# A change to a kernel

A Trainium2 kernel in raw Bass. Each change is traced through the code before it is run; then its result is given, and at the end why.

## The inputs

From the reference program:

~~~python
D_MODEL = 1024
BATCH = 1
SEQ = 512
DEPTH = 2
DEC_BATCH = 8
DEC_SEQ = 8
PAST_LEN = 4096
PAGE_SIZE = 128
N_MIXERS = 2
N_HGRN_LAYERS = (DEPTH + 1) // 2
N_S5_LAYERS = DEPTH // 2
HGRN_HEAD_DIM = 128
HGRN_HEADS = D_MODEL // HGRN_HEAD_DIM
HGRN_CHUNK = 32
S5_GROUP_CH = 16
S5_GROUPS = D_MODEL // S5_GROUP_CH
S5_STATE = 64
S5_DT_MIN = 1e-3
S5_DT_MAX = 1e-1
D_FF = 2816
MACARON_SCALE = 0.5
EPS = 1e-6
GATE_FLOOR = 1e-30
kernel_name = "hgrn2_s5_macaron_hybrid_step"
_drawn_inputs = setup_inputs
def setup_inputs(seed: int = 0) -> dict:
    key = jax.random.key(seed)
    ks = iter(jax.random.split(key, 32))
    f32 = jnp.float32
    def nrm(shape, scale):
        return jax.random.normal(next(ks), shape, f32) * scale
    def gain(shape):
        return 1.0 + nrm(shape, 0.02)
    D, F = D_MODEL, D_FF
    G, GC, P = S5_GROUPS, S5_GROUP_CH, S5_STATE
    H, K = HGRN_HEADS, HGRN_HEAD_DIM
    NA, NB = N_HGRN_LAYERS, N_S5_LAYERS
    return {
        "x_prompt": nrm((BATCH, SEQ, D), 1.0),
        "x_sample": nrm((DEC_BATCH, DEC_SEQ, D), 1.0),
        "state_hgrn": nrm((NA, DEC_BATCH, H, K, K), 0.3),
        "state_s5_re": nrm((NB, DEC_BATCH, G, P), 0.1),
        "state_s5_im": nrm((NB, DEC_BATCH, G, P), 0.1),
        "ln_ffn1": gain((DEPTH, D)),
        "ffn1_w_in": nrm((DEPTH, D, 2 * F), D ** -0.5),
        "ffn1_w_out": nrm((DEPTH, F, D), F ** -0.5),
        "ln_mix": gain((DEPTH, D)),
        "ln_ffn2": gain((DEPTH, D)),
        "ffn2_w_in": nrm((DEPTH, D, 2 * F), D ** -0.5),
        "ffn2_w_out": nrm((DEPTH, F, D), F ** -0.5),
        "hgrn_lb_logits": nrm((DEPTH, D), 0.1),
        "hgrn_w_in": nrm((NA, D, 4 * D), D ** -0.5),
        "hgrn_gnorm": gain((NA, K)),
        "hgrn_w_out": nrm((NA, D, D), D ** -0.5),
        "s5_a_re": -0.5 + nrm((NB, G, P), 0.01),
        "s5_a_im": jnp.pi * jnp.arange(P, dtype=f32) + nrm((NB, G, P), 0.01),
        "s5_log_dt": jax.random.uniform(next(ks), (NB, G), f32, math.log(S5_DT_MIN), math.log(S5_DT_MAX)),
        "s5_b_re": nrm((NB, G, P, GC), (2 * GC) ** -0.5),
        "s5_b_im": nrm((NB, G, P, GC), (2 * GC) ** -0.5),
        "s5_c_re": nrm((NB, G, GC, P), (2 * P) ** -0.5),
        "s5_c_im": nrm((NB, G, GC, P), (2 * P) ** -0.5),
        "s5_d": nrm((NB, D), 1.0),
        "s5_w_glu": nrm((NB, D, 2 * D), D ** -0.5),
        "ln_final": gain((D,)),
    }
def setup_inputs(seed=0):
    import zlib
    import numpy as np
    out = dict(_drawn_inputs(seed))
    spreads = {}
    factors = {'ln_ffn1': 3.681,
     'ln_ffn2': 5.747,
     'hgrn_gnorm': 15.982,
     's5_a_re': 16.727,
     's5_c_re': 24.504,
     's5_c_im': 24.648,
     'ln_final': 7.822}
    for name, (base, spread) in spreads.items():
        noise = np.random.default_rng([zlib.crc32(name.encode()), seed]).standard_normal(out[name].shape)
        drawn = base * np.exp(spread * noise) if base else spread * noise
        out[name] = __import__('jax').numpy.asarray(drawn.astype(out[name].dtype))
    for name, factor in factors.items():
        out[name] = (out[name] * factor).astype(out[name].dtype)
    return out
~~~

## The kernel

This version passes the check below. Parts that the changes do not touch are left out, as marked.

~~~python
from contextlib import ExitStack
import concourse.bass as bass
from concourse import mybir
F32 = mybir.dt.float32
F32R = mybir.dt.float32r
I32 = mybir.dt.int32
U8 = mybir.dt.uint8
ALU = mybir.AluOpType
ACT = mybir.ActivationFunctionType
D_MODEL = 1024
SEQ = 512
DEC_BATCH = 8
# ... lines 13 to 15 left out
GROUPS = 64
GROUP_CH = 16
# ... lines 18 to 20 left out
P = 128
# ... lines 22 to 26 left out
NK = D_MODEL // P
# ... lines 28 to 34 stand in the diff
FORM_OF = (0, 1, 4, 2, 5, 3, 6)
HALVINGS = (1, 2, 4, 8, 16, 32, 64)
LEVELS = 1 + len(HALVINGS)
SAMPLE_LEVELS = 4
LIFT = 8
BLOCKS = T // LIFT
PROMPT_BLOCKS = SEQ // LIFT
ST = GROUPS // 2
ST_CT = ST // NK
# ... lines 44 to 48 left out
        self.kind, self.name, self.pairs, self.kt, self.cols = kind, name, pairs, kt, cols
        self.size = kt * cols * P
        self.pair0, self.tile0 = at["pair"], at["tile"]
# ... lines 52 to 58 left out
def phases():
    at = {"pair": 0, "tile": 0}
    out = []
    def ffn(name):
        f0 = 0
        for g, n in enumerate(FAST_GROUPS if name in FAST else F_GROUPS):
            if name in FAST:
                up = Phase("sup", (name, g), 0, NK, 2, at)
                up.units, up.v0 = n, FAST.index(name) * UNITS + f0
            else:
                up = Phase("up", (name, g), n // 2, NK, 2, at)
# ... lines 70 to 81 left out
class Chain:
    def __init__(self, eng, sem):
        self.eng, self.sem, self.base, self.n = eng, sem, 0, 0
# ... lines 85 to 92 left out
    def settle(self):
        done, self.base, self.n = self.n, self.base + self.n, 0
        return done
def build_trunk(nc, x_prompt, x_sample, state_hgrn, state_s5_re, state_s5_im, ln_ffn1, ffn1_w_in, ffn1_w_out,
# ... lines 97 to 124 left out
    eps_t = sb("eps_t", [P, 1])
    table = sb("table", [P, 1])
# ... lines 127 to 133 left out
    rho8 = sb("rho8", [P, ST])
# ... lines 135 to 207 left out
    TABLE = 4 * ST * PROMPT_BLOCKS
# ... lines 209 to 211 left out
    tab_c = sb("tab_c", [P, ST, PROMPT_BLOCKS], at=table_at)
    tab_s = sb("tab_s", [P, ST, PROMPT_BLOCKS], at=table_at + TABLE)
    tab_r = sb("tab_r", [P, ST, PROMPT_BLOCKS], at=table_at + 2 * TABLE)
    tab_t = sb("tab_t", [P, ST, PROMPT_BLOCKS // 2], at=table_at - TABLE // 2)
# ... lines 216 to 218 left out
    band = sb("band", [P, 2 * P - GROUP_CH], at=band_at)
# ... lines 220 to 277 left out
    def sem(name):
        return ctx.enter_context(nc.semaphore(name))
    with ctx:
# ... lines 281 to 300 left out
        free = [sem(f"free{s}") for s in range(2)]
# ... lines 302 to 372 left out
        band_done = sem("band_done")
# ... lines 374 to 391 left out
        a_ld = [sem(f"a_ld{b}") for b in range(2)]
        b_ld = [sem(f"b_ld{b}") for b in range(2)]
        d_ld = [sem(f"d_ld{b}") for b in range(3)]
        sum1_done = [sem(f"sum1_done{b}") for b in range(2)]
        sum3_done = [sem(f"sum3_done{b}") for b in range(2)]
# ... lines 397 to 399 left out
        prod_done = sem("prod_done")
# ... lines 401 to 406 stand in the diff
        form_ready = sem("form_ready")
        up_at, at = {}, 0
        for p in PH:
            if p.kind == "up":
# ... lines 411 to 415 left out
        x_at, at = {}, 0
        for p in PH:
            if p.fast:
                x_at[p.name] = at
# ... lines 420 to 432 stand in the diff
# ... lines 433 to 444 left out
        def spare_tile(ph, i, j, a):
# ... lines 446 to 451 stand in the diff
            return s_raw6[v % 3][:] if f == 6 else s_raw[v % 2][f // 2][:, f % 2]
# ... lines 453 to 483 left out
        def level_halves(ap, n):
            half = HALVINGS[n - 1]
# ... lines 486 to 492 left out
        def _(sp):
# ... lines 494 to 521 left out
            def load_pair(ph, i):
                for j in range(2):
# ... lines 524 to 533 left out
                    else:
                        for r in range(2):
                            k0, k1 = r * ph.kt // 2, (r + 1) * ph.kt // 2
# ... lines 537 to 552 stand in the diff
                        for s in range(2):
                            sp.wait_ge(full[s], glu_ph.tile0 + 2 * glu_ph.pairs - 1)
                near = first or after_glu
# ... lines 556 to 559 left out
                sp.dma_start(raw_of(v, 0), w[0][:, :, 0, f, :]).then_inc(a_ld[v % 2], 16)
                if v >= 3:
                    sp.wait_ge(prod_done, 7 * (v - 3) + 7)
# ... lines 563 to 574 stand in the diff
                sp.dma_start(raw_of(v, 4), w[0][:, :, 1, f, :]).then_inc(b_ld[v % 2], 16)
# ... lines 576 to 589 left out
            def spread_taps(ct):
                for t in range(LIFT):
                    at = (LIFT - 1 - t) * GROUP_CH
                    src = kz_d[ct, :, :, at:at + P].rearrange("g c q -> c g q")
                    sp.dma_start(wi_d[ct, t * GROUP_CH:(t + 1) * GROUP_CH], src).then_inc(wi_st_done, 16)
# ... lines 595 to 614 left out
            for ph in PH:
# ... lines 616 to 630 left out
                elif makes_s5:
                    for i in range(ph.pairs):
# ... lines 633 to 639 stand in the diff
                            sp.wait_ge(ssq_done, 3 * NK + 1)
# ... lines 641 to 646 left out
                elif ph.kind == "glu":
# ... lines 648 to 667 left out
                    for r, s in enumerate((re_s, im_s)):
                        v = s[0].rearrange("b g p -> b (g p)").rearrange("b (s q) -> (b s) q", q=P)
# ... lines 670 to 677 stand in the diff
                        if v < 6:
                            spread_taps(v - 2)
                        elif 8 <= v < 12:
                            spread_taps(v - 4)
# ... lines 682 to 688 stand in the diff
                        load_pair(ph, i)
                elif ph.kind == "hgrn_out":
# ... lines 691 to 694 left out
                    load_unit(0)
                    load_unit(1)
# ... lines 697 to 717 left out
        def _(pool):
            nc.gpsimd.memset(ident[:], 0.0).then_inc(begun, 1)
            nc.gpsimd.memset(ones[:], 1.0).then_inc(consts, 1)
            nc.gpsimd.memset(eps_t[:], EPS).then_inc(consts, 1)
# ... lines 722 to 731 left out
                                    pattern=[[-DEC_SEQ, DEC_BATCH]], channel_multiplier=1).then_inc(consts, 1)
# ... lines 733 to 742 stand in the diff
            act.dma_start(x_rows[:, 0:CHUNKS, 0:w], x_v[:, :, 0:w]).then_inc(x_in, 16)
            act.dma_start(x_rows[0:SAMPLE, CHUNKS, :], x_sample.rearrange("b t d -> (b t) d")).then_inc(x_in, 16)
            lam_rows = s5_a_re[0].rearrange("g p -> (g p)").rearrange("(s q) -> s q", q=P)
            act.dma_start(lam_in[0:ST, :], lam_rows).then_inc(lam_ld, 16)
            lam_rows = s5_a_im[0].rearrange("g p -> (g p)").rearrange("(s q) -> s q", q=P)
            act.dma_start(lam_in[ST:2 * ST, :], lam_rows).then_inc(lam_ld, 16)
            act.dma_start(dt_in[2 * ST:3 * ST, :], s5_log_dt[0].rearrange("(s g) -> s g", g=2)).then_inc(lam_ld, 16)
            def split(ph, j, i, prev, i_prev, k0=0):
                if prev is not None:
# ... lines 752 to 754 left out
                    elif prev.kind == "glu":
                        for s in range(2):
                            act.wait_ge(full[s], i_prev * 2 + (prev.tile0 + j + 1))
                    elif prev.cols == 2:
                        act.wait_ge(full[1], i_prev * 2 + (prev.tile0 + j + 1))
                    else:
                        act.wait_ge(full[j], i_prev + (prev.tile0 + 1))
# ... lines 762 to 778 left out
            def norm_tile(r, m, taken):
                gain, fill = NORMS[r]
                act.wait_ge(*taken)
                if r:
                    act.wait_ge(ssq_done, m + (r - 1) * NK)
                act.wait_ge(begun, 1)
                if fill is not None:
                    nc.scalar.activation(cols(h_hi, m), cols(x, m), ACT.Copy, scale=vec[:, bass.ds(m + gain, 1)])\
                        .then_inc(h_hi_done, 1)
                if r:
                    nc.scalar.activation(sq[:], cols(x, m), ACT.Square).then_inc(sq_done, 1)
                if r == len(NORMS) - 1:
# ... lines 791 to 808 stand in the diff
                nc.scalar.activation(hi_group(g), raw_group(v, g), ACT.Copy).then_inc(s_hi_done, 1)
            def form_tile(r, m, taken):
                q, (p, odd) = FORMED.index(r), divmod(m, 2)
                gain = vec[:, NORMS[r][0] + m:NORMS[r][0] + m + 1]
                act.wait_ge(*taken)
                act.wait_ge(ssq_done, m + (r - 1) * NK)
                if odd:
# ... lines 816 to 820 left out
                    nc.scalar.activation(r_odd[:, 0:2], halves(cols(x, m)), ACT.Copy, scale=gain).then_inc(raw_done, 1)
# ... lines 822 to 827 left out
                if not odd:
                    act.wait_ge(form_done, 16 * q + 4 * p + 1)
                    nc.scalar.activation(hf_hi[:, p, 0:2], r_even[:, 0:2], ACT.Copy).then_inc(form_hi_done, 1)
                elif p < KP - 1:
                    act.wait_ge(form_done, 16 * q + 4 * p + 4)
                    nc.scalar.activation(hf_hi[:, p, 2:7], r_odd[:], ACT.Copy).then_inc(form_hi_done, 1)
                else:
                    act.wait_ge(form_done, 16 * q + 4 * p + 2)
                    nc.scalar.activation(hf_hi[:, p, 2:5], r_odd[:, 0:3], ACT.Copy).then_inc(form_hi_done, 1)
                    act.wait_ge(form_done, 16 * q + 4 * p + 4)
                    nc.scalar.activation(hf_hi[:, p, 5:7], r_odd[:, 3:5], ACT.Copy).then_inc(form_hi_done, 1)
            def sup(n, ph):
                base, down_ph, was = up_at[ph.name], PH[n + 1], PH[n - 1]
                def gate_high(vl):
                    act.wait_ge(g_full, base + vl + 1)
                    nc.scalar.activation(cols(fg_hi, vl), ft_g[:], ACT.Copy).then_inc(g_hi_done, 1)
                for vl in range(ph.units):
# ... lines 845 to 849 left out
                    else:
                        act.wait_ge(form_done, 16 * (v // UNITS + 1))
                    nc.scalar.activation(fau[:, 0:HALF], bank_of(v, 0), ACT.Copy).then_inc(snap_done, 1)
# ... lines 853 to 857 left out
                    nc.scalar.activation(fe[:], bank_of(v, 2), ACT.Copy).then_inc(snap_done, 1)
# ... lines 859 to 950 left out
                def unit(i, j, last=False):
                    u = i * 2 + (base + j)
                    t = i * 2 + (ph.tile0 + j)
                    piece = ct0 is not None and not last
                    if ct0 is None or j or isinstance(i, int) and i == 0:
                        split_next(n, ph, j, i, last)
                    if piece and j == 0:
                        c_piece(i + ct0)
                    if ph is PH[0] and j == 0 and isinstance(i, int) and i == 0:
                        take_rstd()
                    elif ph.name[1] == 0 and j == 0 and isinstance(i, int) and i == 0:
                        root(READS[(ph.kind, ph.name)])
                    act.wait_ge(free[0], t + 1)
                    act.wait_ge(g_full, u)
                    nc.scalar.activation(t_s[:], t_a[:], ACT.Silu).then_inc(silu_done, 1)
                    act.wait_ge(g_full, u + 1)
                    act.wait_ge(begun, 1)
                    nc.scalar.activation(cols(g_hi, i * 2 + j), t_g[:], ACT.Copy).then_inc(g_hi_done, 1)
                    if piece and j == 1:
                        split(ph, 1, i + 1, ph, i)
                        store_c(i + ct0)
                        store_b_and_taps(i + ct0)
# ... lines 973 to 979 left out
            def lift(i, j):
                m = i * 2 + j
                if not isinstance(i, int) or i:
                    act.wait_ge(u_st[j], i * 16)
                nc.scalar.activation(u_in[j][:], lifted(cols(x, m)), ACT.Copy,
                                     scale=vec[:, bass.ds(m + NORMS[4][0], 1)]).then_inc(u_in_done, 1)
                act.wait_ge(u_in_done, m + 1)
                act.wait_ge(begun, 1)
                act.dma_start(u_d[m], u_in[j][:]).then_inc(u_st[j], 16)
            def ffn_down(n, ph):
                r = MAKES.get((ph.kind, ph.name))
                ct0 = PIECES.get((ph.kind, ph.name))
                def unit(i, j, last=False):
                    at_once = ph.kind == "hgrn_out" and isinstance(i, int) and i == 0
                    if at_once and j == 0:
                        split(ph, 0, 1, ph, 0, OUT_EARLY)
                    if not at_once:
                        split_next(n, ph, j, i, last)
                    if ct0 is not None:
                        if j == 0:
                            c_piece(i + ct0)
                        else:
                            store_c(i + ct0)
                    split_ahead(n, ph, j, last)
                    taken = (free[j], i + (ph.tile0 + 1))
                    if r in FORMED:
                        m = i * 2 + j
                        if m in (3, 5):
                            unit_high(0, m - 3)
                            unit_high(0, m - 2)
                        form_tile(r, m, taken)
                    elif r is not None:
                        norm_tile(r, i * 2 + j, taken)
                    if r == 4:
                        lift(i, j)
                    if r == 4 and last and j == 0:
                        nc.scalar.activation(table[:], eps_t[:], ACT.Sqrt)
                    if ct0 is not None and j == 1:
                        store_b_and_taps(i + ct0)
# ... lines 1019 to 1030 left out
            def fast_down(n, ph):
                r = MAKES.get((ph.kind, ph.name))
                for m in range(NK):
                    i, j = divmod(m, 2)
                    if m + 2 < NK:
# ... lines 1036 to 1043 stand in the diff
                    nc.scalar.activation(k_t[b][:], pre[:], ACT.Sigmoid, scale=-1.0).then_inc(sig_done, 1)
# ... lines 1045 to 1047 left out
                def project_g(n, b):
                    act.wait_ge(free[1], n * 2 + (ph.tile0 + 2))
                    nc.scalar.activation(s_g[b][:], pre[:], ACT.Silu).then_inc(silu_g, 1)
                def take_turned(m, bank_done, dst, done):
# ... lines 1052 to 1055 left out
                    nc.scalar.activation(dst[:].rearrange("p c q -> p (c q)"), turned_both, ACT.Copy).then_inc(done, 1)
# ... lines 1057 to 1064 left out
                def hold(m, b, n):
# ... lines 1066 to 1068 left out
                    nc.scalar.activation(level_halves(k_at(b, n + 1), n)[:, :, 1], level_halves(k_at(b, n), n)[:, :, 1],
                                         ACT.Copy).then_inc(held_done, 1)
# ... lines 1071 to 1150 left out
            def s5(n, ph):
# ... lines 1152 to 1176 left out
                def z_high(ct):
                    act.wait_ge(t3_full, ct + 1)
                    nc.scalar.activation(halves(z_hi[:, ct]), turned_back(ct), ACT.Copy).then_inc(z_hi_done, 1)
# ... lines 1180 to 1190 left out
                nc.scalar.activation(table[:], eps_t[:], ACT.Sigmoid)
                act.wait_ge(f_full, 1)
                nc.scalar.activation(fp_rows[:].rearrange("p r q -> p (r q)"), ps[0:ST, 4, 0:2 * P], ACT.Copy)\
                    .then_inc(f_done, 1)
                act.wait_ge(f_full, 2)
                nc.scalar.activation(fs_rows[:].rearrange("p r h q -> p (r h q)"), ps[:, 5, :], ACT.Copy)\
                    .then_inc(f_done, 1)
                def unit(i, j, last=False):
                    if not (isinstance(i, int) and i == 0 and j == 0):
# ... lines 1200 to 1212 stand in the diff
                    for j in range(2):
                        unit(i, j, last=i == ph.pairs - 1)
            for n, ph in enumerate(PH):
                if ph.fast:
                    fast_down(n, ph)
                else:
                    {"sup": sup, "up": ffn_up, "down": ffn_down, "hgrn_in": hgrn, "hgrn_out": ffn_down,
                     "glu": s5}[ph.kind](n, ph)
            act.wait_ge(rms_full, 1)
            nc.scalar.activation(y_rs[:, 0:CHUNKS], ps[:, 4, 0:CHUNKS], ACT.Sqrt, scale=1.0 / D_MODEL, bias=eps_t[:])
            nc.scalar.activation(y_rs[0:SAMPLE, CHUNKS:CHUNKS + 1], ps[0:SAMPLE, 4, CHUNKS:CHUNKS + 1], ACT.Sqrt,
                                 scale=1.0 / D_MODEL, bias=eps_t[0:SAMPLE]).then_inc(rms_root, 1)
# ... lines 1225 to 1231 left out
        def _(dve):
            link = Chain(dve, dve_link)
            V = nc.vector
            def norm_tile(r, m):
                gain, fill = NORMS[r]
                if fill is not None:
                    dve.wait_ge(h_hi_done, m + (fill * NK + 1))
                    V.scalar_tensor_tensor(out=cols(h_lo, m), in0=cols(x, m), scalar=vec[:, bass.ds(m + gain, 1)],
                                           in1=f32(cols(h_hi, m)), op0=ALU.mult, op1=ALU.subtract).then_inc(h_ready, 1)
                if r:
                    dve.wait_ge(ssq_done, m + (r - 1) * NK)
                    dve.wait_ge(sq_done, m + ((r - 1) * NK + 1))
                    V.tensor_tensor(ssq[:], ssq[:], sq[:], ALU.add).then_inc(ssq_done, 1)
# ... lines 1245 to 1249 left out
            def rest_next(n, ph, j, i, last):
# ... lines 1251 to 1255 left out
                elif n + 1 < len(PH) and not into_sup(n):
# ... lines 1257 to 1261 left out
            def form_rest(q, p, f0, f1, count):
                dve.wait_ge(form_hi_done, N_FORM * q + count)
                src = r_even[:, f0:f1] if f0 < 2 else r_odd[:, f0 - 2:f1 - 2]
# ... lines 1265 to 1271 stand in the diff
                if not odd:
                    V.tensor_tensor(r_even[:, 1], r_even[:, 0], r_even[:, 2], ALU.subtract).then_inc(form_done, 1)
                    add_square(r, m)
                    form_rest(q, p, 0, 2, 2 * p + 1)
                    return
                dve.wait_ge(form_done, 16 * q + 4 * p + 1)
                V.scalar_tensor_tensor(out=r_odd[:, 2], in0=r_even[:, 1], scalar=-1.0, in1=r_odd[:, 1], op0=ALU.mult,
                                       op1=ALU.subtract).then_inc(form_done, 1)
                V.tensor_tensor(r_odd[:, 3], r_odd[:, 1], r_even[:, 2], ALU.subtract).then_inc(form_done, 1)
                dve.wait_ge(form_done, 16 * q + 4 * p + 2)
                V.scalar_tensor_tensor(out=r_odd[:, 4], in0=r_odd[:, 2], scalar=-1.0, in1=r_odd[:, 0], op0=ALU.mult,
                                       op1=ALU.subtract).then_inc(form_done, 1)
                if p < KP - 1:
                    add_square(r, m)
                    form_rest(q, p, 2, 7, 2 * p + 2)
                else:
                    form_rest(q, p, 2, 5, 2 * p + 2)
# ... lines 1289 to 1310 stand in the diff
                V.tensor_tensor(lo_group(v, g), raw_group(v, g), f32(hi_group(g)), ALU.subtract).then_inc(s_lo_done, 1)
            def sup(n, ph):
# ... lines 1313 to 1331 left out
                def normalised(v):
# ... lines 1333 to 1342 stand in the diff
                    upper_sum(v)
                    reciprocal(FORMED[v // UNITS])
                    normalised(v)
                    unit_rest(v + 1, 2)
                    unit_rest(v + 1, 3)
                for vl in range(ph.units):
# ... lines 1349 to 1371 left out
                        rest(down_ph, 1, 0)
# ... lines 1373 to 1384 stand in the diff
                    V.scalar_tensor_tensor(out=halves(cols(x, m)), in0=pair(j), scalar=-0.5, in1=halves(cols(x, m)),
                                           op0=ALU.mult, op1=ALU.add).then_inc(free[j], 1)
                    if m + 2 < NK:
# ... lines 1388 to 1395 stand in the diff
                dve.wait_ge(ssq_zero, r)
# ... lines 1397 to 1428 left out
            V.tensor_copy(lam_in[2 * ST:3 * ST].rearrange("s (g p) -> s g p", g=2),
                          dt_in[2 * ST:3 * ST].unsqueeze(2).to_broadcast([ST, 2, STATE])).then_inc(dt_done, 1)
# ... lines 1431 to 1573 left out
            def rotation_start():
                for b in range(2):
                    dve.wait_ge(s_st[b], 32 * HEADS // 2 + 1)
                link(V.tensor_copy(tab_c[:, :, 0], rot8[:, 0]))
                link(V.tensor_copy(tab_s[:, :, 0], rot8[:, 1]))
            def rotation_double(n, parts=(0, 1)):
                a_c, a_s = tab_c[:, :, 0:n], tab_s[:, :, 0:n]
                b_c, b_s = (t[:, :, n - 1:n].to_broadcast([P, ST, n]) for t in (tab_c, tab_s))
                o_c, o_s, t = tab_c[:, :, n:2 * n], tab_s[:, :, n:2 * n], tab_t[:, :, 0:n]
                if 0 in parts:
                    link(V.tensor_tensor(o_c, a_c, b_c, ALU.mult))
                    link(V.tensor_tensor(t, a_s, b_s, ALU.mult))
                    link(V.tensor_tensor(o_c, o_c, t, ALU.subtract))
                if 1 in parts:
# ... lines 1588 to 1605 stand in the diff
                link(V.tensor_tensor(t2, a_i, b_i, ALU.mult))
# ... lines 1607 to 1645 left out
            def ffn_up(n, ph):
# ... lines 1647 to 1650 left out
                def unit(i, j, last=False):
                    u = i * 2 + (base + j)
                    t = i * 2 + (ph.tile0 + j)
                    rest_next(n, ph, j, i, last)
                    if ct0 is not None and not last:
                        if j == 0:
                            b_part(i + ct0)
                        else:
                            c_part(i + ct0)
                    dve.wait_ge(full[0], t + 1)
                    scaled(t_a[:], SPARE if spare_tile(ph, i, j, 0) else 0).then_inc(free[0], 1)
                    dve.wait_ge(full[1], t + 1)
                    scaled(t_b[:], 1).then_inc(free[1], 1)
                    dve.wait_ge(g_ready, u)
                    dve.wait_ge(free[1], t + 1)
                    dve.wait_ge(silu_done, u + 1)
                    V.tensor_tensor(t_g[:], t_b[:], t_s[:], ALU.mult).then_inc(g_full, 1)
                    dve.wait_ge(g_hi_done, u + 1)
                    V.tensor_tensor(cols(g_lo, i * 2 + j), t_g[:], f32(cols(g_hi, i * 2 + j)), ALU.subtract)\
                        .then_inc(g_ready, 1)
                first = 0
                if ph is PH[0]:
# ... lines 1673 to 1689 left out
                    long_powers()
# ... lines 1691 to 1718 stand in the diff
                    for j in range(2):
# ... lines 1720 to 1722 left out
                    first = 1
                if first < ph.pairs - 1:
                    with dve.Fori(first, ph.pairs - 1) as i:
# ... lines 1726 to 1735 left out
            def down(n, ph):
# ... lines 1737 to 1739 left out
                if r is not None:
# ... lines 1741 to 1749 stand in the diff
                    if at_once and j == 0:
# ... lines 1751 to 1753 left out
                    if pieces and j == 0:
                        b_part(i + ct0)
# ... lines 1756 to 1770 stand in the diff
                    if r in FORMED:
                        form_tile(r, m)
                    elif r is not None:
                        norm_tile(r, m)
                link.settle()
# ... lines 1776 to 1801 left out
            def hgrn(n_ph, ph):
# ... lines 1803 to 1807 left out
                def update(m, b, n):
                    if n == 0:
                        dve.wait_ge(gates_done, m + 1)
                        dve.wait_ge(free[0], m * 2 + (ph.tile0 + 1))
# ... lines 1812 to 1815 left out
                    half = HALVINGS[n - 1]
# ... lines 1817 to 1988 left out
            def s5(n, ph):
                link.settle()
                crossed = sq[:, 0:2 * ST * DEC_BATCH].rearrange("p (r s b) -> p r s b", r=2, b=DEC_BATCH)
                def sampled_decay():
                    by = [lam8[:, q].unsqueeze(3).to_broadcast([P, 2, ST, DEC_BATCH]) for q in range(2)]
# ... lines 1994 to 1996 left out
# ... lines 1997 to 2002 stand in the diff
                def scale_lifted(ct):
                    dve.wait_ge(u_ld[ct], 16 * LIFT)
                    u = u_lift[:, G_CT * ct:G_CT * (ct + 1), :]
                    V.tensor_tensor(u, u, rs8[:].unsqueeze(1).to_broadcast([P, G_CT, BLOCKS]), ALU.mult).then_inc(u_done, 1)
# ... lines 2007 to 2010 left out
                def states(ct):
# ... lines 2012 to 2022 left out
                    def sampled_states():
                        V.tensor_tensor(s5_fs[:, :, :, tiles].rearrange("p r b s -> p r s b"),
                                        v[:, :, :, PROMPT_BLOCKS:], sampled[:, :, tiles], ALU.add).then_inc(v_read, 1)
# ... lines 2026 to 2063 left out
                link.settle()
                clear_ssq(5)
                def unit(i, j, last=False):
                    t = i * 2 + (ph.tile0 + j)
                    m = i * 2 + j
# ... lines 2069 to 2079 stand in the diff
                    dve.wait_ge(free[0], t + 1)
                    x_m = cols(x, m).rearrange("p (n t) -> p n t", t=LIFT)
                    V.tensor_tensor(x_m, x_m, placed(rstd[:]), ALU.add).then_inc(gs_done, 1)
                    form_tile(5, m)
# ... lines 2084 to 2101 left out
        def _(pe):
# ... lines 2103 to 2192 left out
            def ffn_up(ph):
                first = reads_norm(ph) if (ph.kind, ph.name) in READS else None
# ... lines 2195 to 2282 left out
            def down(ph):
# ... lines 2284 to 2316 left out
            def hgrn(ph):
# ... lines 2318 to 2393 left out
                def step(n, b, m, last=False):
                    first = reads_norm(ph) if isinstance(n, int) and n == 0 else None
# ... lines 2396 to 2440 left out
            def s5(ph):
# ... lines 2442 to 2592 left out
~~~

## The check

Each version is built for the chip and then run in the instruction-level simulator with its race detector on. The run must end, and the outputs must be finite and agree with the reference within bounds. A version can fail by a data race, a semaphore race, a deadlock, NaN or inf, wrong values, a read of memory that it has not written, or a refusal by the build. The simulator fills memory that was never written with NaN and refuses most reads of bytes that still belong to an earlier tile.

## Change 1, to the kernel above

~~~diff
--- before.py
+++ after.py
@@ -28,7 +28,8 @@
 CHUNKS = SEQ // P
 F_GROUPS = (12, 10)
 FAST_GROUPS = (6, 8, 8)
-FAST = ("ffn2_0", "ffn2_1")
+FAST = ("ffn2_0", "ffn1_1", "ffn2_1")
+LATE = 2
 UNITS = sum(FAST_GROUPS)
 KP = 4
 FORMS = 7
@@ -401,6 +402,8 @@
         snap_done = sem("snap_done")
         post_done = sem("post_done")
         down_scaled = sem("down_scaled")
+        pool_sums = sem("pool_sums")
+        decay_table_done = sem("decay_table_done")
         raw_done = sem("raw_done")
         form_done = sem("form_done")
         form_hi_done = sem("form_hi_done")
@@ -420,13 +423,14 @@
                 at += NK
         COL = {"ln_ffn1": 0, "ln_mix": 16, "ln_ffn2": 32, "ln_final": 48, "lb": 56, "s5_d": 72, "gnorm": 80}
         NVEC = 81
-        NORMS = [(COL["ln_ffn1"], 0), (COL["ln_mix"], 1), (COL["ln_ffn2"], None), (COL["ln_ffn1"] + NK, 2),
+        NORMS = [(COL["ln_ffn1"], 0), (COL["ln_mix"], 1), (COL["ln_ffn2"], None), (COL["ln_ffn1"] + NK, None),
                  (COL["ln_mix"] + NK, None), (COL["ln_ffn2"] + NK, None), (COL["ln_final"], None)]
         MAKES = {("down", ("ffn1_0", 1)): 1, ("hgrn_out", ("hgrn", 0)): 2, ("down", ("ffn2_0", 2)): 3,
-                 ("down", ("ffn1_1", 1)): 4, ("glu", ("s5", 0)): 5, ("down", ("ffn2_1", 2)): 6}
-        FORMED = (2, 5)
+                 ("down", ("ffn1_1", 2)): 4, ("glu", ("s5", 0)): 5, ("down", ("ffn2_1", 2)): 6}
+        FORMED = (2, 3, 5)
+        V_LATE = LATE * UNITS
         PIECES = {("down", ("ffn1_0", 0)): 0, ("up", ("ffn1_0", 1)): NK // 2}
-        READS = {("up", ("ffn1_0", 0)): 0, ("hgrn_in", ("hgrn", 0)): 1, ("up", ("ffn1_1", 0)): 3}
+        READS = {("up", ("ffn1_0", 0)): 0, ("hgrn_in", ("hgrn", 0)): 1}
         Y_BANK = [6, 0, 2, 4, 6]
         SPARE = 3
         BROADCAST = 5
@@ -446,6 +450,9 @@
             return (ph.kind, ph.name) in READS and isinstance(i, int) and i == 0 and (j, a) == (1, 0)
         hgrn_ph = next(p for p in PH if p.kind == "hgrn_in")
         glu_ph = next(p for p in PH if p.kind == "glu")
+        POOLED = (UNITS, UNITS + 1)
+        def n_sum(v):
+            return v // 2 + 1 - sum(p <= v and p % 2 == v % 2 for p in POOLED)
         N_FORM = 2 * KP + 1
         BANKS = ((0, 6, 7), (3, 1, 2))
         def raw_of(v, f):
@@ -537,16 +544,16 @@
                             sp.dma_start(dst[:, 0, k0:k1], src[0][:, k0:k1]).then_inc(w_dma[j], 16)
             def load_unit(v):
                 q, f = divmod(v, UNITS)
-                w = ffn2_w_in[q].rearrange("(k two p) (a f c) -> two p k a f c", two=2, p=P, a=2, c=P)
+                w = (ffn2_w_in[0], ffn1_w_in[1], ffn2_w_in[1])[q].rearrange("(k two p) (a f c) -> two p k a f c", two=2, p=P, a=2, c=P)
                 first = q == 0 and v < 2
-                after_glu = q == 1 and v < UNITS + 2
+                after_glu = q == LATE and v < V_LATE + 2
                 if first:
                     sp.wait_ge(full[1], hgrn_ph.tile0 + 2 * hgrn_ph.pairs)
                     sp.wait_ge(o_full, HEADS)
                 if after_glu:
                     sp.wait_ge(z_ready, NK)
                     sp.wait_ge(f_done, 2)
-                    if v == UNITS:
+                    if v == V_LATE:
                         for j in range(2):
                             sp.wait_ge(w_ready[j], glu_ph.pair0 + glu_ph.pairs)
                     else:
@@ -563,12 +570,12 @@
                 sp.dma_start(raw_of(v, 6), w[1][:, :, 1, f, :]).then_inc(d_ld[v % 3], 16)
                 freed(1)
                 sp.dma_start(raw_of(v, 1), w[0][:, :, 1, f, :]).then_inc(a_ld[v % 2], 16)
-                if v == UNITS + 1:
+                if v == V_LATE + 1:
                     for s in range(2):
                         sp.wait_ge(full[s], glu_ph.tile0 + 2 * glu_ph.pairs)
                 freed(3)
                 sp.dma_start(raw_of(v, 3), w[1][:, :, 0, f, :]).then_inc(b_ld[v % 2], 16)
-                if v == UNITS:
+                if v == V_LATE:
                     for s in range(2):
                         sp.wait_ge(full[s], glu_ph.tile0 + 2 * glu_ph.pairs - 1)
                 freed(4)
@@ -633,7 +640,7 @@
                         load_pair(ph, i)
                         if i < NK // 2:
                             load_piece(i + PIECES[(ph.kind, ph.name)])
-                elif ph.kind == "down" and ph.name == ("ffn1_1", 1):
+                elif ph.kind == "down" and ph.name == ("ffn1_1", 2):
                     for i in range(ph.pairs):
                         load_pair(ph, i)
                         if i == 1:
@@ -670,8 +677,8 @@
                         sp.dma_start(v.rearrange("(h r) q -> r h q", h=2), fs_rows[:, r]).then_inc(f_st, 16)
                     with sp.Fori(1, ph.pairs) as i:
                         load_pair(ph, i)
-                    load_unit(UNITS)
-                    load_unit(UNITS + 1)
+                    load_unit(V_LATE)
+                    load_unit(V_LATE + 1)
                 elif ph.kind == "sup":
                     for v in range(ph.v0 + 2, ph.v0 + ph.units):
                         load_unit(v)
@@ -682,7 +689,7 @@
                 elif ph.fast:
                     load_pair(ph, 0)
                     n_up = ph.f0 + ph.kt
-                    if n_up < UNITS:
+                    if n_up < UNITS or ph.name[0] == "ffn2_0":
                         for v in range(2):
                             load_unit(FAST.index(ph.name[0]) * UNITS + n_up + v)
                     with sp.Fori(1, ph.pairs) as i:
@@ -733,10 +740,12 @@
             pool.wait_ge(consts, 7)
             nc.gpsimd.affine_select(out=own_seq[:], in_=own_seq[:], compare_op=ALU.is_ge, fill=0.0, base=DEC_SEQ - 1,
                                     pattern=[[DEC_SEQ, DEC_BATCH]], channel_multiplier=-1).then_inc(consts, 1)
-            for v in range(2 * UNITS):
+            for v in POOLED:
                 pool.wait_ge(a_ld[v % 2], 32 * (v // 2 + 1))
                 pool.wait_ge(d_ld[v % 3], 16 * (v // 3 + 1))
-                nc.gpsimd.dma_start(raw_of(v, 1), raw_of(v, 6), accum_op=ALU.add).then_inc(sum1_done[v % 2], 16)
+                nc.gpsimd.dma_start(raw_of(v, 1), raw_of(v, 6), accum_op=ALU.add).then_inc(pool_sums, 16)
+                pool.wait_ge(b_ld[v % 2], 32 * (v // 2 + 1))
+                nc.gpsimd.dma_start(raw_of(v, 4), raw_of(v, 0), accum_op=ALU.add).then_inc(pool_sums, 16)
         @block.scalar
         def _(act):
             x_v, w = x_prompt[0].rearrange("(c p) d -> p c d", p=P), D_MODEL // 2
@@ -791,18 +800,21 @@
                     nc.scalar.activation(cols(y_n, m), cols(x, m), ACT.Copy, scale=vec[:, bass.ds(m + gain, 1)])\
                         .then_inc(yn_done, 1)
             def unit_high(v, g):
-                if v % UNITS:
+                if v:
                     act.wait_ge(prod_done, 7 * (v - 1) + (2, 4, 6, 7)[g])
-                elif v == 0 and g == 0:
+                elif g == 0:
                     for b in range(2):
                         act.wait_ge(s_st[b], 32 * HEADS // 2 + 1)
-                if g == 0:
-                    act.wait_ge(sum1_done[v % 2], 16 * (v // 2 + 1))
+                if v in POOLED:
+                    act.wait_ge(pool_sums, 32 * (POOLED.index(v) + 1))
+                elif g == 0:
+                    act.wait_ge(sum1_done[v % 2], n_sum(v))
                 if g == 1:
                     act.wait_ge(b_ld[v % 2], 32 * (v // 2 + 1))
                     act.wait_ge(sums_done, 2 * v + 1)
                 if g == 2:
-                    act.wait_ge(sum3_done[v % 2], v // 2 + 1)
+                    if v not in POOLED:
+                        act.wait_ge(sum3_done[v % 2], n_sum(v))
                     act.wait_ge(sums_done, 2 * v + 2)
                 if g == 3:
                     act.wait_ge(d_ld[v % 3], 16 * (v // 3 + 1))
@@ -1036,8 +1048,21 @@
                         split(ph, j, i + 1, ph, i)
                     elif m + 2 == NK and n + 1 < len(PH) and not into_sup(n):
                         split(PH[n + 1], 0, 0, ph, None)
-                    if r is not None:
-                        norm_tile(r, m, (free[j], i + (ph.tile0 + 1)))
+                    taken = (free[j], i + (ph.tile0 + 1))
+                    if r in FORMED:
+                        if m in (3, 5):
+                            unit_high(FORMED.index(r) * UNITS, m - 3)
+                            unit_high(FORMED.index(r) * UNITS, m - 2)
+                        form_tile(r, m, taken)
+                    elif r is not None:
+                        norm_tile(r, m, taken)
+                    if r == 4:
+                        lift(i, j)
+                        if m == 1:
+                            later = rho8[:].unsqueeze(2).to_broadcast([P, ST, PROMPT_BLOCKS - 1])
+                            nc.scalar.activation(tab_r[:, :, 1:], later, ACT.Copy).then_inc(decay_table_done, 1)
+                        if m == NK - 2:
+                            nc.scalar.activation(table[:], eps_t[:], ACT.Sqrt)
             def hgrn(n_ph, ph):
                 def project_f(n, b):
                     act.wait_ge(free[1], n * 2 + (ph.tile0 + 1))
@@ -1200,13 +1225,13 @@
                         split_next(n, ph, j, i, last)
                     t = i * 2 + (ph.tile0 + j)
                     if last and j == 1:
-                        unit_high(UNITS, 0)
+                        unit_high(V_LATE, 0)
                     act.wait_ge(full[1], t + 1)
                     act.wait_ge(gs_done, i * 2 + j)
                     nc.scalar.activation(halves(rstd[:]), pair(1), ACT.Sigmoid).then_inc(free[1], 1)
                     if last and j == 1:
                         for g in range(1, 4):
-                            unit_high(UNITS, g)
+                            unit_high(V_LATE, g)
                     split_ahead(n, ph, j, last)
                     form_tile(5, i * 2 + j, (gs_done, i * 2 + (j + 1)))
                 for i in range(ph.pairs):
@@ -1265,7 +1290,7 @@
                 V.tensor_tensor(hf_lo[:, p, f0:f1], src, f32(hf_hi[:, p, f0:f1]), ALU.subtract).then_inc(form_ready, 1)
             def form_tile(r, m):
                 q, (p, odd) = FORMED.index(r), divmod(m, 2)
-                if m == 0 and q == 1:
+                if m == 0 and q == LATE:
                     dve.wait_ge(f_done, 2)
                     dve.wait_ge(f_st, 64)
                 dve.wait_ge(raw_done, NK * q + m + 1)
@@ -1289,22 +1314,27 @@
                     add_square(r, m)
                     form_rest(q, p, 5, 7, 2 * p + 3)
             def sum_three(v):
-                dve.wait_ge(a_ld[v % 2], 32 * (v // 2 + 1))
-                dve.wait_ge(b_ld[v % 2], 32 * (v // 2 + 1))
-                V.tensor_tensor(raw_of(v, 4), raw_of(v, 4), raw_of(v, 0), ALU.add).then_inc(sum3_done[v % 2], 1)
-                if v % UNITS >= 2:
+                if v in POOLED:
+                    dve.wait_ge(pool_sums, 32 * (POOLED.index(v) + 1))
+                else:
+                    dve.wait_ge(a_ld[v % 2], 32 * (v // 2 + 1))
+                    dve.wait_ge(d_ld[v % 3], 16 * (v // 3 + 1))
+                    V.tensor_tensor(raw_of(v, 1), raw_of(v, 1), raw_of(v, 6), ALU.add).then_inc(sum1_done[v % 2], 1)
+                    dve.wait_ge(b_ld[v % 2], 32 * (v // 2 + 1))
+                    V.tensor_tensor(raw_of(v, 4), raw_of(v, 4), raw_of(v, 0), ALU.add).then_inc(sum3_done[v % 2], 1)
+                    dve.wait_ge(sum1_done[v % 2], n_sum(v))
+                if v >= 2:
                     dve.wait_ge(prod_done, 7 * (v - 2) + 3)
-                dve.wait_ge(sum1_done[v % 2], 16 * (v // 2 + 1))
                 V.tensor_tensor(raw_of(v, 2), raw_of(v, 1), raw_of(v, 0), ALU.add).then_inc(sums_done, 1)
             def sum_fourth(v):
                 dve.wait_ge(b_ld[v % 2], 32 * (v // 2 + 1))
                 dve.wait_ge(sums_done, 2 * v + 1)
-                if v % UNITS >= 2:
+                if v >= 2:
                     dve.wait_ge(prod_done, 7 * (v - 2) + 6)
                 V.tensor_tensor(raw_of(v, 5), raw_of(v, 2), raw_of(v, 3), ALU.add).then_inc(sums_done, 1)
             def unit_rest(v, g):
-                if g == 0:
-                    dve.wait_ge(sum3_done[v % 2], v // 2 + 1)
+                if g == 0 and v not in POOLED:
+                    dve.wait_ge(sum3_done[v % 2], n_sum(v))
                 if g < 2:
                     dve.wait_ge(sums_done, 2 * v + g + 1)
                 dve.wait_ge(s_hi_done, 4 * v + g + 1)
@@ -1333,10 +1363,10 @@
                     dve.wait_ge(post_done, 3 * v + 2)
                     V.tensor_tensor(fca[:], fca[:], rstd[:], ALU.mult).then_inc(post_done, 1)
                 def first_unit(v):
-                    if v:
+                    if v == V_LATE:
                         sum_three(v + 1)
                     unit_rest(v + 1, 0)
-                    if v:
+                    if v == V_LATE:
                         sum_fourth(v + 1)
                     lower_sum(v)
                     unit_rest(v + 1, 1)
@@ -1373,12 +1403,45 @@
                     if nxt is not None:
                         unit_rest(nxt, 2)
                         unit_rest(nxt, 3)
+            def ahead(v, m):
+                if m == 2:
+                    sum_three(v)
+                    sum_fourth(v)
+                elif m in (4, 6):
+                    unit_rest(v, m - 4)
+                    unit_rest(v, m - 3)
+                elif m == NK - 1:
+                    sum_three(v + 1)
+                    sum_fourth(v + 1)
+            def tables(m):
+                if m == 0:
+                    link(V.memset(band[:], 0.0))
+                    V.memset(band[:, P - GROUP_CH:P], 1.0).then_inc(band_done, 1)
+                    V.memset(tab_r[:, :, 0:1], 0.0)
+                    rotation_start()
+                    rotation_double(1)
+                elif m == 1:
+                    rotation_double(2)
+                    rotation_double(4)
+                elif m == 2:
+                    rotation_double(8)
+                elif m == 3:
+                    rotation_length()
+                elif m == 4:
+                    rotation_double(16)
+                elif m == 5:
+                    rotation_double(32, (0,))
+                elif m == 6:
+                    rotation_double(32, (1,))
             def fast_down(n, ph):
                 r = MAKES.get((ph.kind, ph.name))
+                link.settle()
                 if r is not None:
                     clear_ssq(r)
                 for m in range(NK):
                     i, j = divmod(m, 2)
+                    if r in FORMED:
+                        ahead(FORMED.index(r) * UNITS, m)
                     dve.wait_ge(full[j], i + (ph.tile0 + 1))
                     V.tensor_tensor(pair(j), pair(j), halves(rstd[:]), ALU.mult).then_inc(down_scaled, 1)
                     dve.wait_ge(down_scaled, x_at[ph.name] + m + 1)
@@ -1388,8 +1451,12 @@
                         rest(ph, j, i + 1)
                     elif m + 2 == NK and n + 1 < len(PH) and not into_sup(n):
                         rest(PH[n + 1], 0, 0)
-                    if r is not None:
+                    if r in FORMED:
+                        form_tile(r, m)
+                    elif r is not None:
                         norm_tile(r, m)
+                    if r == 4:
+                        tables(m)
             def clear_ssq(r):
                 dve.wait_ge(norm_full, r)
                 V.memset(ssq[:], 0.0).then_inc(ssq_zero, 1)
@@ -1588,18 +1655,15 @@
                     link(V.tensor_tensor(o_s, a_c, b_s, ALU.mult))
                     link(V.tensor_tensor(t, a_s, b_c, ALU.mult))
                     link(V.tensor_tensor(o_s, o_s, t, ALU.add))
-            def rotation_length(half):
-                at = slice(half * PROMPT_BLOCKS // 2, (half + 1) * PROMPT_BLOCKS // 2)
-                c, s, r, t = tab_c[:, :, at], tab_s[:, :, at], tab_r[:, :, at], tab_t[:]
+            def rotation_length():
+                n = PROMPT_BLOCKS // 4
+                c, s, r, t = tab_c[:, :, 0:n], tab_s[:, :, 0:n], tab_t[:, :, 0:n], tab_t[:, :, n:2 * n]
                 link(V.tensor_tensor(r, c, c, ALU.mult))
                 link(V.tensor_tensor(t, s, s, ALU.mult))
                 link(V.tensor_tensor(r, r, t, ALU.add))
                 link(V.tensor_scalar(r, r, -0.5, 1.5, ALU.mult, ALU.add))
                 link(V.tensor_tensor(c, c, r, ALU.mult))
                 link(V.tensor_tensor(s, s, r, ALU.mult))
-            def decay_table():
-                link(V.memset(tab_r[:, :, 0:1], 0.0))
-                link(V.tensor_copy(tab_r[:, :, 1:], rho8[:].unsqueeze(2).to_broadcast([P, ST, PROMPT_BLOCKS - 1])))
             def complex_mult(out_r, out_i, a, b, t1, t2, done, negate_i=False):
                 (a_r, a_i), (b_r, b_i) = a, b
                 link(V.tensor_tensor(t1, a_r, b_r, ALU.mult))
@@ -1691,28 +1755,6 @@
                     unit(4, 1)
                     level_masks(3, len(HALVINGS))
                     first = 5
-                if ph.name == ("ffn1_1", 0):
-                    unit(0, 0)
-                    unit(0, 1)
-                    rotation_start()
-                    for n_known in (1, 2, 4):
-                        rotation_double(n_known)
-                    unit(1, 0)
-                    rotation_double(8)
-                    unit(1, 1)
-                    rotation_double(16)
-                    unit(2, 0)
-                    rotation_double(32, (0,))
-                    unit(2, 1)
-                    rotation_double(32, (1,))
-                    unit(3, 0)
-                    rotation_length(0)
-                    unit(3, 1)
-                    rotation_length(1)
-                    unit(4, 0)
-                    decay_table()
-                    unit(4, 1)
-                    first = 5
                 link.settle()
                 at, per = link.base, PIECE_LINKS if ct0 is not None else 0
                 if not first:
@@ -1741,9 +1783,6 @@
                     if ph.kind == "hgrn_out":
                         dve.wait_ge(o_ready, HEADS)
                     clear_ssq(r)
-                if r == 4:
-                    link(V.memset(band[:], 0.0))
-                    V.memset(band[:, P - GROUP_CH:P], 1.0).then_inc(band_done, 1)
                 scale = 1.0 if ph.kind == "hgrn_out" else 0.5
                 def unit(i, j, last=False):
                     at_once = ph.kind == "hgrn_out" and isinstance(i, int) and i == 0
@@ -1756,15 +1795,7 @@
                         c_part(i + ct0)
                     m = i * 2 + j
                     if r in FORMED:
-                        if m == 2:
-                            sum_three(0)
-                            sum_fourth(0)
-                        elif m in (4, 6):
-                            unit_rest(0, m - 4)
-                            unit_rest(0, m - 3)
-                        elif m == NK - 1:
-                            sum_three(1)
-                            sum_fourth(1)
+                        ahead(0, m)
                     dve.wait_ge(full[j], i + (ph.tile0 + 1))
                     V.scalar_tensor_tensor(out=halves(cols(x, m)), in0=pair(j), scalar=scale,
                                            in1=halves(cols(x, m)), op0=ALU.mult, op1=ALU.add).then_inc(free[j], 1)
@@ -1997,6 +2028,7 @@
                     link(V.tensor_tensor(sampled, sampled, crossed, ALU.add))
                     link.settle()
                 dve.wait_ge(ssq_done, 4 * NK)
+                dve.wait_ge(decay_table_done, 1)
                 dve.wait_ge(sd_done, 5)
                 V.reciprocal(rs8[:], rs8[:]).then_inc(rstd_done, 1)
                 dve.wait_ge(rstd_done, 4)
@@ -2069,11 +2101,11 @@
                     if not (isinstance(i, int) and i == 0 and j == 0):
                         rest_next(n, ph, j, i, last)
                     if m == NK - 1:
-                        sum_three(UNITS)
-                        unit_rest(UNITS, 0)
-                        sum_fourth(UNITS)
+                        sum_three(V_LATE)
+                        unit_rest(V_LATE, 0)
+                        sum_fourth(V_LATE)
                         for g in range(1, 4):
-                            unit_rest(UNITS, g)
+                            unit_rest(V_LATE, g)
                     dve.wait_ge(full[0], t + 1)
                     dve.wait_ge(free[1], t + 1)
                     V.tensor_tensor(halves(rstd[:]), pair(0), halves(rstd[:]), ALU.mult).then_inc(free[0], 1)
~~~

### Trace

1. Hunks, in order.
 - `FAST` gains "ffn1_1"; `LATE = 2`. Units run 0..65, with `UNITS` = 6+8+8 = 22.
 - New semaphores `pool_sums` and `decay_table_done`.
 - `NORMS`, `MAKES`, `FORMED`, `READS`: norm 3 becomes formed, and norm 4 is made by `("down", ("ffn1_1", 2))`.
 - `POOLED` = (22, 23), and `n_sum`.
 - SP: weight source by q, late gates at 44/45, units 22 and 23 loaded during ffn2_0's last down.
 - Pool: two accumulating DMAs for each of 22 and 23, all on `pool_sums`.
 - ACT: `unit_high` waits; `fast_down` forms, lifts and fills `tab_r`; the glu end uses 44.
 - DVE: `sum_three` does both sums for other units; `ahead`, `tables`, shorter `rotation_length`; the table block in `ffn_up` and `decay_table` are removed; `s5` waits for `decay_table_done`.

2. Do unit indices meet the right weights? q = v // 22 picks `(ffn2_w_in[0], ffn1_w_in[1], ffn2_w_in[1])[q]`, the order of `FAST`. For ffn2_0's downs, `n_up` is 6, 14, 22, so pairs (6,7), (14,15), (22,23) are loaded. ffn1_1's sups load v0+2 onward, and its first two downs load 28,29 and 36,37. Its last down takes the earlier `("ffn1_1", 2)` branch and loads no unit; 44 and 45 come at the end of glu. Every unit is loaded once.

3. Are the DVE sum counters right? `n_sum(20)` = 11, and the increments on `sum1_done[0]` are units 0,2..20, eleven. `n_sum(24)` = 13-1 = 12, and unit 24 brings the twelfth. `n_sum(44)` = 23-1 = 22, from 23 even units less unit 22. The odd side agrees: `n_sum(45)` = 22. `sum3_done` has the same membership. Calls with v in `POOLED` skip these semaphores in `sum_three`, `unit_high` and `unit_rest`. Closed.

4. Do the Pool waits match the loads? For v=22: `a_ld[0]` 32·12, `d_ld[1]` 16·8 (units 1,4..22 are eight), `b_ld[0]` 384. For v=23: `a_ld[1]` 384, `d_ld[2]` 16·8 (2,5..23), `b_ld[1]` 384. All are exact. GpSimd accumulation in a DMA is legal by the Trainium skill's DMA page. The two DMAs of one unit write different slots, 1 and 4, and only read 6 and 0. Operands are legal.

5. What does `pool_sums` say at each consumer? Pool issues four DMAs, each `.then_inc(pool_sums, 16)`: 22 slot 1, 22 slot 4, 23 slot 1, 23 slot 4. Consumers wait `32 * (POOLED.index(v) + 1)`: 32 for unit 22, 64 for unit 23. The second means everything has landed. The first is meant to mean that the first two have.

6. Can the third DMA be in flight while the second is? Between them Pool executes only `pool.wait_ge(a_ld[v % 2], ...)` and the `d_ld` wait for v=23; there is no wait on `pool_sums`. Those loads come from `load_unit(23)`, which SP issues straight after `load_unit(22)`. Its printed gate is `prod_done, 7 * (v - 3) + 7` = 147, unit 20's last product. The body of `freed` is left out, but units 22 and 23 use different parities of `s_raw` and different `s_raw6` slots (1 and 2), so buffer reuse supplies no reason to wait for unit 22's sums. Products of units up to 21 finish before the down's matmuls on the in-order PE.

7. So loads 22 and 23 can both be present before Pool's first sum finishes. Pool then issues 22's slot-4 DMA and 23's slot-1 DMA back to back. The Trainium skill's DMA page says each DMA's engines post +1 separately, that two DMAs in flight sharing one semaphore let an early engine of the later one fill the count, and that nothing orders DMAs across the engines. Thus 16 + 15 from unit 22 and 1 from unit 23 meets 32 while part of slot 4 is unsummed.

8. Who relies on it? DVE `sum_three(22)` at m=2 waits 32 and then adds slots 1 and 0. ACT `unit_high(22, 0)` and later groups wait 32 too, and group 2 handles sums depending on slot 4. `sums_done` is itself produced behind the same early wait. No other semaphore covers the landing of slot 4 for v=22, since `sum3_done` is skipped. The removed form used `sum1_done[v % 2]`, which kept neighbouring units on separate counters. This one stays open as a real semaphore race.

9. Does the tile order deadlock at the 22 handoff? SP issues pair 0 and units 22, 23 before pairs 1..3. DVE m=2 waits for `pool_sums` and both unit-22 sums. ACT at m=3 needs `sums_done` 45, made at DVE m=2; at m=5 it needs 46, also made there. DVE at m=4 and m=6 consumes the `s_hi_done` counts so produced. At m=7 DVE sums unit 23. `first_unit(22)` no longer repeats it because `v == V_LATE` is false. There is no cycle.

10. At glu's end DVE m=7 calls `sum_three(44)`. Its slot-4 load is gated on `full` at tile0+7, and PE has seven tiles by then because m=6 was released. ACT `unit_high(44, 0)` needs DVE's slot-1 sum, which needs only `a_ld` and `d_ld`. No cycle.

11. Tables. m=0 yields 2 columns, m=1 8, m=2 16, m=3 normalises 16, m=4 32, m=5 and m=6 64. `tab_t` has 32 columns; `rotation_length` uses 0:16 and 16:32. ACT writes `tab_r[:, :, 1:]`, DVE column 0, disjoint; DVE waits `decay_table_done` before the scans. The unlinked memset of column 0 precedes linked instructions on a strict-FIFO engine. Whether `table_at` overlaps the live `fg_hi` is left out.

12. Counters around norms: r=3 forms use q=1, `raw_done` 8+m+1 and `form_done` 16+..., r=5 uses q=2. `ssq_done` at r=4 begins after 24, matching SP's `3 * NK + 1`. The `rstd_done` producers other than the printed `rs8` reciprocal are left out, so the unchanged 4 cannot be checked.

13. Weighing: the only fault on printed lines is the wait at 32 on `pool_sums`, which unit 23's increments can help to meet. It depends on timing for wrong data, but a race detector need not see bad values. Other counts close, with aliasing and the norm reciprocal unseen. The forecast is a semaphore race, with doubt over whether the detector treats DMAs of one Pool queue as ordered.

Verdict before the run: it fails with a semaphore race (chance of passing: 36 in 100).

### Result

The version failed with a semaphore race.

~~~text
SemaphoreRace: DVE (I-8516) waits for semaphore $246 pool_sums >= 32, which can be met by Pool (I-1978) (incremented it to 16), Pool (I-1980) (incremented it to 32) and also by Pool (I-1983) (incremented it to 48), Pool (I-1985) (incremented it to 64): on hardware the wait may pass after either.
~~~

## Trying a fix

Steps 5 to 8 found it. In the message I-1978 and I-1980 are unit 22's DMAs, reaching 16 and 32; I-1983 and I-1985 are unit 23's, reaching 48 and 64. DVE's wait for 32 (I-8516) needs unit 23's increments ordered after unit 22's, so Pool itself must wait for 32 between the units.

~~~diff
--- before.py
+++ after.py
@@ -742,4 +742,5 @@
                                     pattern=[[DEC_SEQ, DEC_BATCH]], channel_multiplier=-1).then_inc(consts, 1)
             for v in POOLED:
+                pool.wait_ge(pool_sums, 32 * POOLED.index(v))
                 pool.wait_ge(a_ld[v % 2], 32 * (v // 2 + 1))
                 pool.wait_ge(d_ld[v % 3], 16 * (v // 3 + 1))
~~~

For unit 22 the new wait is for 0 and passes; for unit 23 it is for 32. The increments to 48 and 64 then follow both counted ones, so every wait for 32 means unit 22's slots 1 and 4 have landed. Unit 22's DMAs depend only on loads, so no cycle arises, and no semaphore is added. The remaining doubt is a hidden second fault: `rstd_done` at the unchanged 4, or an overlap of the tables with memory still in use. Chance of passing: 66 in 100.

The patched version passed the check.

The run confirms that one Pool wait for 32 ends the race, and shows no second fault in the simulator; it was not run on a chip. This is a cure: unit 23's additions now follow unit 22's, so their overlap is given up. "Pool itself must wait" is too strong, since a semaphore for each unit would separate the counts too. That no cycle arises rests in part on the left-out body of `freed`, which helps to gate unit 22's loads; the run that passed bears it out.

## Why change 1 failed

The deciding rule is settled for waits on at least a count of DMA increments: an uncounted increment is safe only when ordered after the wait or after the counted increments; the new Pool wait supplies the latter. A chip could be harmed: engine completions of unit 23 can fill the count while slot 4 or slot 1 of unit 22 is partly unsummed. Before the change, `sum1_done[v % 2]` separated neighbouring units, and slot 4 was summed on DVE.

The trace in hindsight. Steps 5 to 8 decided it, and they hold. The result settles step 13's doubt: the detector does not treat the increments of two unwaited DMAs of one Pool queue on one semaphore as ordered.

Step 6 rested on the left-out `freed`, and step 11's `table_at` and step 12's other `rstd_done` producers stayed unseen; the patched version, whose edit touches none of these, shows no simulator failure there.

To carry over. When a change puts the DMAs of two buffers on one semaphore, check whether the later buffer's DMAs can be issued before the earlier buffer's have landed; if so, a wait for less than the total of both does not show which has landed.
